# Layer-0 modulation tiles share the streaming weight buffers, and the background Vector-engine modulation stream is paced over more steps

A Trainium2 kernel in Tile, reviewed for correctness before it was run.

## The reference

~~~python
import jax, jax.numpy as jnp
from jax import lax
import numpy as np
D_MODEL = 2048
BATCH = 1
SEQ = 256
DEPTH = 4
GRID_W = 64
CTX_LEN = 256
N_MIXERS = 3
D_BRANCH = D_MODEL
NORM_EPS = 1e-6
FOURIER_GROUPS = 8
HEAD_DIM = 64
N_HEADS = D_BRANCH // HEAD_DIM
N_KV_HEADS = 4
GQA_GROUP = N_HEADS // N_KV_HEADS
WINDOW = 128
BLOCK = 128
BAND = 3 * BLOCK
ROPE_BASE = 10000.0
ATTN_SCALE = HEAD_DIM ** -0.5
NEG_INF = -1e30
ATTN_IN = (N_HEADS + 2 * N_KV_HEADS) * HEAD_DIM + D_BRANCH
CONV_WIDTH = 31
N_FOURIER_LAYERS = (DEPTH + 2) // 3
N_ATTN_LAYERS = (DEPTH + 1) // 3
N_CONV_LAYERS = DEPTH // 3
kernel_name = 'hybrid_fourier_window_conformer_dit'
def rms_norm(x, g):
    xf = x.astype(jnp.float32)
    y = xf * lax.rsqrt(jnp.mean(xf * xf, axis=-1, keepdims=True) + NORM_EPS)
    return (y * g.astype(jnp.float32)).astype(x.dtype)
def layer_norm(x, g, b):
    xf = x.astype(jnp.float32)
    mu = jnp.mean(xf, axis=-1, keepdims=True)
    var = jnp.mean(jnp.square(xf - mu), axis=-1, keepdims=True)
    y = (xf - mu) * lax.rsqrt(var + NORM_EPS) * g.astype(jnp.float32) + b.astype(jnp.float32)
    return y.astype(x.dtype)
def ada_modulation(cond, w, b):
    m = jax.nn.silu(cond) @ w + b
    return jnp.split(m, 3, axis=-1)
def axial_rope_tables(n_tokens):
    rows = n_tokens // GRID_W
    row = jnp.repeat(jnp.arange(rows), GRID_W).astype(jnp.float32)
    col = jnp.tile(jnp.arange(GRID_W), rows).astype(jnp.float32)
    quarter = HEAD_DIM // 4
    inv_freq = ROPE_BASE ** (-jnp.arange(quarter, dtype=jnp.float32) / quarter)
    ang_r = row[:, None] * inv_freq[None, :]
    ang_c = col[:, None] * inv_freq[None, :]
    ang = jnp.concatenate([ang_r, ang_r, ang_c, ang_c], axis=-1)
    return jnp.cos(ang), jnp.sin(ang)
def apply_rope(x, cos, sin):
    n = x.shape[1]
    bshape = (1, n) + (1,) * (x.ndim - 3) + (HEAD_DIM,)
    xf = x.astype(jnp.float32)
    xr = xf.reshape(x.shape[:-1] + (2, 2, HEAD_DIM // 4))
    rot = jnp.stack([-xr[..., 1, :], xr[..., 0, :]], axis=-2).reshape(x.shape)
    return (xf * cos.reshape(bshape) + rot * sin.reshape(bshape)).astype(x.dtype)
def fourier_mix(h, w_in, w_out):
    b, n, _ = h.shape
    u, z = jnp.split(h @ w_in, 2, axis=-1)
    ug = u.reshape(b, n, FOURIER_GROUPS, D_BRANCH // FOURIER_GROUPS).astype(jnp.float32)
    mixed = jnp.fft.fft2(ug, axes=(1, 3), norm='ortho').real
    y = mixed.reshape(b, n, D_BRANCH).astype(h.dtype) * jax.nn.silu(z)
    return y @ w_out
def conformer_conv_mix(h, w_in, dw_w, dw_b, ln_g, ln_b, w_out):
    a, a_gate, z = jnp.split(h @ w_in, 3, axis=-1)
    g = a * jax.nn.sigmoid(a_gate)
    pad = CONV_WIDTH // 2
    y = lax.conv_general_dilated(
        g, dw_w[:, None, :].astype(g.dtype), window_strides=(1,),
        padding=[(pad, pad)], dimension_numbers=('NWC', 'WIO', 'NWC'),
        feature_group_count=D_BRANCH) + dw_b
    y = jax.nn.silu(layer_norm(y, ln_g, ln_b))
    return (y * jax.nn.silu(z)) @ w_out
def split_qkvz(h, w_in):
    b, n, _ = h.shape
    proj = h @ w_in
    q_end = N_HEADS * HEAD_DIM
    k_end = q_end + N_KV_HEADS * HEAD_DIM
    v_end = k_end + N_KV_HEADS * HEAD_DIM
    q = proj[..., :q_end].reshape(b, n, N_KV_HEADS, GQA_GROUP, HEAD_DIM)
    k = proj[..., q_end:k_end].reshape(b, n, N_KV_HEADS, HEAD_DIM)
    v = proj[..., k_end:v_end].reshape(b, n, N_KV_HEADS, HEAD_DIM)
    z = proj[..., v_end:]
    return q, k, v, z
def sink_softmax(s, sink):
    s_sink = jnp.broadcast_to(sink[None, :, :, None, None], s.shape[:-1] + (1,))
    p = jax.nn.softmax(jnp.concatenate([s, s_sink], axis=-1), axis=-1)
    return p[..., :-1]
def window_attention_mix(h, hc, w_in, sink, w_out, cos, sin, with_ctx_out):
    b, n, _ = h.shape
    n_ctx = hc.shape[1]
    n_blocks = n // BLOCK
    q, k, v, z = split_qkvz(h, w_in)
    qc, kc, vc, zc = split_qkvz(hc, w_in)
    q = apply_rope(q, cos, sin) * ATTN_SCALE
    k = apply_rope(k, cos, sin)
    sink = sink.reshape(N_KV_HEADS, GQA_GROUP).astype(jnp.float32)
    pad = ((0, 0), (BLOCK, BLOCK), (0, 0), (0, 0))
    kp = jnp.pad(k, pad)
    vp = jnp.pad(v, pad)
    q_off = jnp.arange(BLOCK)[:, None]
    k_off = jnp.arange(BAND)[None, :] - BLOCK
    rel_ok = jnp.abs(q_off - k_off) <= WINDOW
    def block(bi):
        start = bi * BLOCK
        qb = lax.dynamic_slice_in_dim(q, start, BLOCK, axis=1)
        kb = lax.dynamic_slice_in_dim(kp, start, BAND, axis=1)
        vb = lax.dynamic_slice_in_dim(vp, start, BAND, axis=1)
        kpos = start + k_off
        valid = rel_ok & (kpos >= 0) & (kpos < n)
        s_loc = jnp.einsum('bqhgd,bkhd->bhgqk', qb, kb).astype(jnp.float32)
        s_loc = jnp.where(valid, s_loc, NEG_INF)
        s_ctx = jnp.einsum('bqhgd,bkhd->bhgqk', qb, kc).astype(jnp.float32)
        p = sink_softmax(jnp.concatenate([s_loc, s_ctx], axis=-1), sink).astype(v.dtype)
        return (jnp.einsum('bhgqk,bkhd->bqhgd', p[..., :BAND], vb)
                + jnp.einsum('bhgqk,bkhd->bqhgd', p[..., BAND:], vc))
    o = lax.map(block, jnp.arange(n_blocks))
    o = jnp.moveaxis(o, 0, 1).reshape(b, n, D_BRANCH)
    out = (o * jax.nn.silu(z)) @ w_out
    if not with_ctx_out:
        return out, None
    s_c = jnp.einsum('bqhgd,bkhd->bhgqk', qc * ATTN_SCALE, kc).astype(jnp.float32)
    p_c = sink_softmax(s_c, sink).astype(vc.dtype)
    oc = jnp.einsum('bhgqk,bkhd->bqhgd', p_c, vc).reshape(b, n_ctx, D_BRANCH)
    out_c = (oc * jax.nn.silu(zc)) @ w_out
    return out, out_c
def setup_inputs(seed: int = 0) -> dict:
    key = jax.random.key(seed)
    ks = jax.random.split(key, 20)
    f32 = jnp.float32
    def nrm(k, shape, s):
        return jax.random.normal(k, shape, f32) * s
    d, e = D_MODEL, D_BRANCH
    return {
        'x': nrm(ks[0], (BATCH, SEQ, d), 1.0),
        'c': nrm(ks[1], (BATCH, d), 1.0),
        'ctx': nrm(ks[2], (BATCH, CTX_LEN, d), 1.0),
        'c_ctx': nrm(ks[3], (d,), 1.0),
        'norm_g': 1.0 + nrm(ks[4], (DEPTH, d), 0.05),
        'ada_w': nrm(ks[5], (DEPTH, d, 3 * d), 0.5 * d ** -0.5),
        'ada_b': nrm(ks[6], (DEPTH, 3 * d), 0.02),
        'four_w_in': nrm(ks[7], (N_FOURIER_LAYERS, d, 2 * e), d ** -0.5),
        'four_w_out': nrm(ks[8], (N_FOURIER_LAYERS, e, d), e ** -0.5),
        'attn_w_in': nrm(ks[9], (N_ATTN_LAYERS, d, ATTN_IN), d ** -0.5),
        'attn_sink': nrm(ks[10], (N_ATTN_LAYERS, N_HEADS), 0.5),
        'attn_w_out': nrm(ks[11], (N_ATTN_LAYERS, e, d), e ** -0.5),
        'conv_w_in': nrm(ks[12], (N_CONV_LAYERS, d, 3 * e), d ** -0.5),
        'conv_dw_w': nrm(ks[13], (N_CONV_LAYERS, CONV_WIDTH, e), CONV_WIDTH ** -0.5),
        'conv_dw_b': nrm(ks[14], (N_CONV_LAYERS, e), 0.02),
        'conv_ln_g': 1.0 + nrm(ks[15], (N_CONV_LAYERS, e), 0.05),
        'conv_ln_b': nrm(ks[16], (N_CONV_LAYERS, e), 0.02),
        'conv_w_out': nrm(ks[17], (N_CONV_LAYERS, e, d), e ** -0.5),
        'final_g': 1.0 + nrm(ks[18], (d,), 0.05),
    }
def reference(x, c, ctx, c_ctx, norm_g, ada_w, ada_b, four_w_in, four_w_out,
              attn_w_in, attn_sink, attn_w_out, conv_w_in, conv_dw_w, conv_dw_b,
              conv_ln_g, conv_ln_b, conv_w_out, final_g):
    n_tokens = x.shape[1]
    cos, sin = axial_rope_tables(n_tokens)
    for i in range(DEPTH):
        kind, j = i % N_MIXERS, i // N_MIXERS
        with_ctx = i < DEPTH - 1
        shift, scale, gate = ada_modulation(c, ada_w[i], ada_b[i])
        h = rms_norm(x, norm_g[i]) * (1.0 + scale[:, None, :]) + shift[:, None, :]
        shift_c, scale_c, gate_c = ada_modulation(c_ctx, ada_w[i], ada_b[i])
        hc = rms_norm(ctx, norm_g[i]) * (1.0 + scale_c) + shift_c
        if kind == 0:
            o = fourier_mix(h, four_w_in[j], four_w_out[j])
            oc = fourier_mix(hc, four_w_in[j], four_w_out[j]) if with_ctx else None
        elif kind == 1:
            o, oc = window_attention_mix(h, hc, attn_w_in[j], attn_sink[j], attn_w_out[j],
                                         cos, sin, with_ctx)
        else:
            conv_args = (conv_w_in[j], conv_dw_w[j], conv_dw_b[j], conv_ln_g[j],
                         conv_ln_b[j], conv_w_out[j])
            o = conformer_conv_mix(h, *conv_args)
            oc = conformer_conv_mix(hc, *conv_args) if with_ctx else None
        x = x + gate[:, None, :] * o
        if with_ctx:
            ctx = ctx + gate_c * oc
    return rms_norm(x, final_g)
_drawn_inputs = setup_inputs
def setup_inputs(seed=0):
    import zlib
    import numpy as np
    out = dict(_drawn_inputs(seed))
    spreads = {}
    factors = {'ctx': 4.026,
     'norm_g': 3.09,
     'ada_b': 2.86,
     'attn_sink': 64.0,
     'conv_dw_b': 8.0,
     'conv_ln_g': 7.604,
     'conv_ln_b': 25.312}
    for name, (base, spread) in spreads.items():
        noise = np.random.default_rng([zlib.crc32(name.encode()), seed]).standard_normal(out[name].shape)
        drawn = base * np.exp(spread * noise) if base else spread * noise
        out[name] = __import__('jax').numpy.asarray(drawn.astype(out[name].dtype))
    for name, factor in factors.items():
        out[name] = (out[name] * factor).astype(out[name].dtype)
    return out
~~~

## The kernel before

This version passed the check below.

Parts that the change does not touch are left out, as marked.

~~~python
import math
from contextlib import ExitStack
import numpy as np
import concourse.bass as bass
import concourse.tile as tile
from concourse import mybir
from concourse.masks import make_identity
from concourse._compat import with_exitstack
F32 = mybir.dt.float32
F32R = mybir.dt.float32r
BF16 = mybir.dt.bfloat16
AF = mybir.ActivationFunctionType
ALU = mybir.AluOpType
AX = mybir.AxisListType
PSUM = bass.MemoryType.PSUM
P = 128
D = 2048
KT = D // P
EPS = 1e-6
TAPS = 31
PAD = TAPS // 2
SPLIT_PRIO = 300
A0U = 7.5
T0U = 6.5
T0O = 9
T1 = 14.25
T1O = 18.25
T2 = 21
T2Z = 21
T2O = 24
T3S = 24.5
SA = 22
SV = 26
SV1 = 28
SV2 = 22
LASTK = 1
WI = 5
OWN = 1
BS = 3
BS3 = 0
JZ = 8
A0Z = 2
PB1 = 0
PB1O = 0
PB2 = 0
CSP = 15
T0A = 1
LNW = 4
RP = 300
RP2 = 0
FH = 300
FJ = 3
FK = 0
NS1 = 2
TZ = 3
AWB = 4
RB = 4
TB = 3
CH = 300
HPK = 6
RES = 200
ZG = 23
F3 = 2, 3, 6, 8
NORM = 3, 4
@with_exitstack
def dit_kernel(ctx: ExitStack, tc: tile.TileContext, x, c, ctxt, c_ctx, norm_g, ada_w, ada_b,
               four_w_in, four_w_out, attn_w_in, attn_sink, attn_w_out, conv_w_in, conv_dw_w,
               conv_dw_b, conv_ln_g, conv_ln_b, conv_w_out, final_g, dft, rope, maskc, out):
    nc = tc.nc
    mm = nc.tensor.matmul
    cp = ctx.enter_context(tc.tile_pool(name="cp", bufs=1))
    wp = ctx.enter_context(tc.tile_pool(name="wp", bufs=1))
    ps_rs = ctx.enter_context(tc.tile_pool(name="ps_rs", bufs=1, space=PSUM))
    def rs_bank(n="rsb"):
        return ps_rs.tile([P, 512], F32, tag="rs", name=nm(n))
    def pool(st, name, space=None):
        kw = {} if space is None else {"space": space}
        return st.enter_context(tc.tile_pool(name=name, bufs=1, reuse_waits="tile", **kw))
# ... lines 79 to 82 left out
    def tmp(shape=(P, 512), dt=F32):
        return wp.tile(list(shape), dt, tag="tmp", bufs=TB, name=nm("tmp"))
    ident = cp.tile([P, P], F32, name="ident")
    make_identity(nc, ident)
    ones = cp.tile([P, P], F32, name="ones")
    nc.vector.memset(ones[:], 1.0)
    eps_t = cp.tile([P, 1], F32, name="eps_t")
    nc.vector.memset(eps_t[:], EPS)
    sel = cp.tile([P, 2], F32, name="sel")
    for o in range(2):
        nc.vector.tensor_reduce(sel[:, o:o + 1], ident[:, o:o + 97:32], axis=AX.X, op=ALU.add)
    sel8 = cp.tile([P, 8], F32, name="sel8")
    nc.vector.tensor_copy(sel8[:].rearrange("p (g o) -> p g o", g=4),
                          ident[:].rearrange("p (g r) -> p g r", g=4)[:, :, 0:2])
    csil = cp.tile([P, KT, 2], F32, name="csil")
    adabT = cp.tile([P, 192], F32, name="adabT")
    ngT = cp.tile([P, 64], F32, name="ngT")
    colT = cp.tile([P, 64], F32, name="colT")
    modc = [cp.tile([P, 48, 2 if l < 2 else 1], F32, name=f"modc{l}") for l in range(4)]
    def rows_T(dst, srcs, q=nc.scalar):
        n = sum(s.shape[0] for s in srcs)
        t = tmp((P, P))
        o = 0
        for s in srcs:
            q.dma_start(t[o:o + s.shape[0], :], s)
            o += s.shape[0]
        pt = rs_bank("rt")
        nc.tensor.transpose(pt[:, :n], t[:n, :], ident[:n, :n])
        if dst is not None:
            nc.vector.tensor_copy(dst, pt[:, :n])
        return pt
    def w_rows(w, k0, c0, n=2):
        return w[k0 * P:(k0 + n) * P, c0:c0 + 512].rearrange("(k p) c -> p k c", p=P)
    def w_pairs(w, g, c0):
        return w[g * 256:(g + 1) * 256, c0:c0 + 512].rearrange("(p e) c -> p e c", e=2)
    wbox = [None, None, 0, None, 0]
    every = [0, 0]
    def w_piece(src, deint=False, lo_eng=None, n=2, prio=SPLIT_PRIO):
        pl, nb = wbox[0], 2
        if wbox[3] is not None:
            wbox[4] += 1
            if wbox[4] % 3 == 1:
                pl, nb = wbox[3], 1
        raw = pl.tile([P, 2, 512], F32, tag="raw", bufs=nb, name=nm("raw"))
        if isinstance(src, list):
            for b, v in enumerate(src):
                nc.sync.dma_start(raw[:, :, b * 256:(b + 1) * 256], v)
        else:
            nc.sync.dma_start(raw[:, 0:n, :], src)
        pl, nb = wbox[0], 2
        if wbox[1] is not None:
            wbox[2] += 1
            if wbox[2] % 3 == 1:
                pl, nb = wbox[1], 1
        hi = pl.tile([P, 2, 512], F32R, tag="whi", bufs=nb, name=nm("whi"))
        lo = pl.tile([P, 2, 512], F32R, tag="wlo", bufs=nb, name=nm("wlo"))
# ... lines 139 to 144 left out
        eng = lo_eng or nc.vector
        if every[0] and lo_eng is None:
            every[1] += 1
            if every[1] % every[0] == 0:
                eng = nc.gpsimd
        with tc.high_priority(offset=prio):
            parts = n if eng is nc.vector else 1
            h = iv.shape[1] // parts
            for a in range(parts):
                c = slice(a * h, (a + 1) * h)
# ... lines 155 to 157 left out
    def gemm_T(outs, piece, rhs, kts, pump=None, span=(0, KT), n=2, narrow=None):
        for i, kt in enumerate(kts):
            whi, wlo = piece(kt)
            for ci, (o, first) in enumerate(outs):
                for k in range(n):
                    hh, hl = rhs(kt + k)
                    a, b = whi[:, k, ci * P:(ci + 1) * P], wlo[:, k, ci * P:(ci + 1) * P]
                    st = first and kt + k == span[0]
                    mm(o, a, hh, start=st, stop=False, skip_group_check=True)
                    mm(o[:, :narrow] if narrow else o, a, hl, start=False, stop=False, skip_group_check=True)
                    mm(o, b, hh, start=False, stop=kt + k == span[1] - 1, skip_group_check=True)
            if pump:
                pump()
    def outs4(banks):
        return [(b[:], True) for b in banks]
    def outs2(banks):
        return [(b[:, 256 * h:256 * h + 256], h == 0) for b in banks for h in range(2)]
    def gemm_N(accs, piece, lhs, kts, pump=None):
        for i, kt in enumerate(kts):
            whi, wlo = piece(kt)
            for m, acc in enumerate(accs):
                for k in range(2):
                    hh, hl = lhs(kt + k, m)
                    st = kt + k == 0
                    mm(acc[:], hh, whi[:, k, :], start=st, stop=False)
                    mm(acc[:], hh, wlo[:, k, :], start=False, stop=False)
                    mm(acc[:], hl, whi[:, k, :], start=False, stop=kt + k == KT - 1)
            if pump:
                pump()
    def ada_tiles(k, n, j, pl, pa):
        w = 2 * P * n
        for q in range(4):
            if j == 0 and q > 1:
                aw = wp.tile([P, D // 2], F32, tag="aw", bufs=AWB, name=nm("aw"))[:].rearrange("p (k c) -> p k c", k=4)
            else:
                aw = pl.tile([P, 4, 512], F32, tag="aw", bufs=2, name=nm("aw"))
            for i in range(2):
                c0 = (1 - i) * D + P * k
                nc.sync.dma_start(aw[:, :, i * P * n:(i + 1) * P * n],
                                  ada_w[0, q * 512:(q + 1) * 512, c0:c0 + P * n].rearrange("(k p) c -> p k c", p=P))
            for g in range(4):
                cs = csil[:, 4 * q + g, :] if q else csil0[:, g, :]
                mm(pa[32 * g:32 * g + cs.shape[-1], :w], cs, aw[:, g, :w],
                   start=q == 0, stop=q == 3, skip_group_check=True)
            if q < 3:
                yield
        with tc.high_priority(offset=FH if j < FJ else 0):
            a = tmp()
            nc.scalar.copy(a[:, :w], pa[:, :w])
            for i in range(2 * n):
                mm(pa[:, 2 * i:2 * i + 2], a[:, i * P:(i + 1) * P], sel[:], start=True, stop=True)
            for i, c0 in enumerate((16 + k, k)):
                dst = modc[0][:, c0:c0 + n, :]
                nc.vector.tensor_add(dst, pa[:, 2 * n * i:2 * n * (i + 1)].rearrange("p (k o) -> p k o", o=2),
                                     adabT[:, c0:c0 + n].unsqueeze(2).to_broadcast([P, n, 2]))
                if i == 0:
                    nc.vector.scalar_tensor_tensor(dst, dst, 1.0, ngT[:, k:k + n].unsqueeze(2).to_broadcast([P, n, 2]),
                                                   op0=ALU.add, op1=ALU.mult)
        yield
    def ada_group(l, s, st):
        pa = acc = None
        for kt in range(KT):
            aw = st.get(l, s, kt)
            if st.pe:
                fp = pa is None
                if fp:
                    pa = psa_box[0].tile([P, 512], F32, tag="ada", name=nm("pa"))
                cs = csil[:, kt, :]
                if fp:
                    cs = wp.tile([P, 40], F32, tag="cpad", name="cpad")[:, :32]
                    nc.vector.memset(cs, 0.0)
                    nc.vector.tensor_copy(cs[:, 0:2], csil[:, kt, :])
                for g in range(4):
                    mm(pa[32 * g:32 * g + cs.shape[-1], :], cs, aw[g // 2][:, 512 * (g % 2):512 * (g % 2) + 512],
                       start=fp, stop=kt == KT - 1, skip_group_check=True)
            else:
                cc = csil[:, kt, 0:1]
                fd = acc is None
                if fd:
                    acc = cp.tile([P, D], F32, tag="adacc", name=nm("adacc"))
                w = D // 2
                for i in range(2):
                    cs = slice(w * i, w * i + w)
                    if fd:
                        ins = nc.vector.tensor_scalar(acc[:, cs], aw[i][:], cc, None, op0=ALU.mult)
                    else:
                        ins = nc.vector.scalar_tensor_tensor(acc[:, cs], aw[i][:], cc, acc[:, cs],
                                                             op0=ALU.mult, op1=ALU.add)
                    if ada_v.behind is not None:
                        tc.add_manual_dep(ins.ins, ada_v.behind.ins.name,
                                          mybir.DependencyInfo(mybir.DependencyClass.NoSync, mybir.DependencyReason.DATA),
                                          reason="the start of a layer goes first")
                        ada_v.behind = None
            yield
        no = 2 if acc is None else 1
        if acc is not None:
            fp = pa is None
            if fp:
                pa = rs_bank("pa")
            for g in range(4):
                mm(pa[32 * g:32 * g + 32, :], ones[:, :32], acc[:, 512 * g:512 * g + 512],
                   start=fp, stop=True, skip_group_check=True)
        a = tmp()
        nc.scalar.copy(a[:], pa[:])
        for j in range(4):
            mm(pa[:, 8 * j:8 * j + 8], a[:, j * P:(j + 1) * P], sel8[:], start=True, stop=True, skip_group_check=True)
        no = min(no, 2 if l < 2 else 1)
        dst = modc[l][:, 16 * s:16 * s + 16, 0:no]
        c0 = 48 * l + 16 * s
        for o in range(no):
            dv = modc[l][:, 16 * s:16 * s + 16, o].rearrange("p (g j) -> p g j", g=4)
            nc.vector.tensor_add(dv, pa[:, :32].rearrange("p (j g o) -> p g j o", g=4, o=2)[:, :, :, o],
                                 adabT[:, c0:c0 + 16].rearrange("p (g j) -> p g j", g=4))
        if s == 1:
            g = ngT[:, 16 * l:16 * l + 16].unsqueeze(2).to_broadcast([P, 16, no])
# ... lines 273 to 275 left out
    class Stream:
# ... lines 277 to 280 left out
        def get(self, l, s, kt):
            aw = []
            for h in range(2):
                t = wp.tile([P, D // 2], F32, tag="aw", bufs=AWB, name=nm("aw"))
                c0 = s * D + h * (D // 2)
                nc.sync.dma_start(t[:], ada_w[l, kt * P:(kt + 1) * P, c0:c0 + D // 2])
                aw.append(t)
            return aw
        def run(self):
            for l, s in self.todo:
                yield from ada_group(l, s, self)
        def pump(self, k):
            self.credit += k
            while self.credit >= 1 and self.done < KT * len(self.todo):
                self.credit -= 1
                self.close()
# ... lines 297 to 299 left out
        def close(self):
            if self.open:
                next(self.it)
                self.open = False
        def plan(self, quarters, steps):
            self.rate = max(0.0, (4 * quarters - self.done) / steps)
            self.goal = 4 * quarters
        def step(self):
# ... lines 308 to 311 left out
        def until(self, l, s):
            need = KT * (self.todo.index((l, s)) + 1)
            self.credit = 0.0
            self.pump(max(0, need - self.done))
            if self.done == need:
                self.close()
    ada_a = Stream(True, [(0, 2), (1, 0), (1, 1)])
    ada_v = Stream(False, [(1, 2)] + [(l, s) for l in (2, 3) for s in range(3)])
    def shift(l, kt, o):
        return modc[l][:, kt, o:o + 1]
# ... lines 322 to 325 left out
    def rstd_bc(sc, tag="ss", first=None, keep=False):
        r = wp.tile([P, 4], F32, tag="rcol", bufs=2, name=nm("rcol"))
# ... lines 328 to 338 left out
        rs = cp.tile([P, 256], F32, tag=tag, name=nm("rstd"))
        nc.scalar.copy(rs[:], pt[:, :256])
        return rs
    class Stats:
        def __init__(self, tag="ss", eng=None, late=False):
            self.k, self.tag, self.eng, self.late = 0, tag, eng or nc.vector, late
            self.ss = cp.tile([P, 256], F32, tag=tag, name=nm("ss"))
            self.last = []
        def add(self, src, out=None):
            if self.k == 0 or self.k >= KT - LASTK:
# ... lines 349 to 351 left out
            if self.k >= KT - LASTK:
                self.last.append(dst)
            elif self.k:
                self.eng.tensor_add(self.ss[:], self.ss[:], dst[:, :256])
# ... lines 356 to 363 left out
        def flush(self):
            self.pt = rs_bank("pss")
            for i, t in enumerate([self.ss] + self.last):
                self.col(t, i == 0, i == len(self.last))
        def col(self, t, first=None, stop=None):
            first = self.k == KT - LASTK if first is None else first
            stop = self.k == KT if stop is None else stop
            for m in range(2):
                mm(self.pt[:, m:m + 1], t[:, m * P:(m + 1) * P], ones[:, 0:1],
                   start=first and m == 0, stop=stop, skip_group_check=True)
        def cols(self):
            return self.pt
        def rstd(self, first=None, keep=False):
            return rstd_bc(self.cols()[:, 0:2], self.tag, first, keep)
    def sqrt_table(s):
        t = wp.tile([P, 4], F32, tag="rcol", bufs=2, name=nm("warm"))
        nc.scalar.activation(t[:, 0:1], s, AF.Sqrt)
    built = [None]
    def build_h(xt, rs, l, kt, o, hh, hl):
        t = tmp()
        n = xt.shape[-1]
        nc.vector.scalar_tensor_tensor(t[:, :n], xt, scale(l, kt, o), rs, op0=ALU.mult, op1=ALU.mult)
        nc.scalar.activation(hh, t[:, :n], AF.Identity, bias=shift(l, kt, o), scale=1.0)
# ... lines 387 to 389 left out
    WX = 258
    def new_hx(kt, w=256):
        t = hxp.tile([P, 528 if w == WX else 512], F32R, tag=f"hx{kt}", name=nm("hx"))
        hx[kt] = t[:, 0:w], t[:, 272:528] if w == WX else t[:, 256:512]
        return hx[kt][0][:, 0:256], hx[kt][1]
    class Deferred:
        def __init__(self, l):
            self.l, self.rs, self.done = l, None, 0
            t = wp.tile([P, 40], F32, tag="cpad", name=nm("sh"))
# ... lines 399 to 410 left out
        def norm(self, st):
            with tc.high_priority(offset=CH):
                st.flush()
                r = wp.tile([P, 4], F32, tag="rcol", bufs=2, name=nm("rcol"))
# ... lines 415 to 420 left out
            with tc.high_priority(offset=CH):
                self.prs = rs_bank("prs")
                mm(self.prs[:, :256], ones[:], dg[:, :256], start=True, stop=True)
                self.rs = cp.tile([P, 256], F32, tag="ss", name=nm("rstd"))
# ... lines 425 to 437 left out
    def boundary(st, l, hold=False):
# ... lines 439 to 443 left out
        with tc.high_priority(offset=CH):
            rs = st.rstd(first)
            for kt in range(2, HPK):
                build(kt, rs[:])
        ada_v.behind = built[0]
        if hold:
            yield
# ... lines 451 to 455 left out
    xT = [cp.tile([P, 256], F32, name=f"xT{k}") for k in range(KT)]
    def load_dft(pl):
        raw = tmp()
        raw2 = tmp()
        hi = pl.tile([P, 896], F32R, name=nm("dfth"))
        lo = pl.tile([P, 896], F32R, name=nm("dftl"))
# ... lines 462 to 465 left out
    def fourier_u(accs, tabs, wk, psd, ys, w, dtag):
# ... lines 467 to 469 left out
        u2 = [wk.tile([P, 512], F32, tag=f"u{m}", name=nm("u")) for m in range(len(accs) - 2)]
        for t, b in zip(u2, accs[2:]):
            nc.scalar.copy(t[:], b[:])
        for s in range(w // 256):
            if s:
                us = split_r(u2)
            bs = [psd.tile([P, 512], F32, tag=dtag, bufs=2, name=nm("pb")) for _ in range(2)]
            for g in range(2):
                yield
                for p in range(2):
                    cs = slice(g * 256 + p * P, g * 256 + p * P + P)
                    o = bs[p][:, 256 * g:256 * g + 256]
                    for m, (uh, ul) in enumerate(us):
                        mm(o, uh[:, cs], tm[0][m], start=m == 0, stop=False)
                        mm(o, uh[:, cs], tm[1][m], start=False, stop=False)
                        mm(o, ul[:, cs], tm[0][m], start=False, stop=m == 1)
            t2 = tmp()
            nc.scalar.copy(t2[:], bs[1][:])
# ... lines 488 to 494 left out
            for e, (bh, bl) in enumerate(bsp):
                if e:
                    yield
                pm = psd.tile([P, 512], F32, tag=dtag, bufs=2, name=nm("pm"))
                for q, ks in enumerate((slice(0, 258), slice(258, 512))):
                    tq = slice(e * 256 + q * P, e * 256 + q * P + P)
                    mm(pm[:, ks], th[:, tq], bh[:, ks], start=True, stop=False)
# ... lines 502 to 513 left out
    def split_r(ts, own=True):
        out = []
        for i, t in enumerate(ts):
            h, o = [rbox[0].tile([P, 512], F32R, tag="r", bufs=RB, name=nm("r")) if own or not i
# ... lines 518 to 539 left out
    hxp = ctx.enter_context(tc.tile_pool(name="hxp", bufs=1, reuse_waits="tile"))
# ... lines 541 to 544 left out
    cT = [pc_.tile([P, 2, 256], F32, tag=f"cT{k}", name=f"cT{k}") for k in range(8)]
# ... lines 546 to 551 left out
    csil0 = aw0.tile([P, 4, 32], F32, name="csil0")
# ... lines 553 to 556 left out
    pcs = rows_T(None, [c.rearrange("o (k p) -> (o k) p", p=P),
                        c_ctx.rearrange("(k p) -> k p", p=P)], nc.sync)
    nc.scalar.activation(csil[:], pcs[:, :32].rearrange("p (o k) -> p k o", o=2), AF.Silu)
    nc.vector.tensor_copy(csil0[:, :, 0:2], csil[:, 0:4, :])
    steps = [(k, 1) for k in range(NS1)] + [(k, 2) for k in range(NS1, KT, 2)]
    def ada_start(j):
        return ada_tiles(*steps[j], j, aw0, psa_box[0].tile([P, 512], F32, tag="ada", name=nm("pa")))
    nat = [[], []]
    ssn = aw0.tile([P, 16], F32, name="ssn")
    ssc = aw0.tile([P, 4], F32, name="ssc")
    def load_nat(s, src, w, tags):
        for q in range(D // w):
            for m in range(2):
                t = hp.tile([P, w], F32, tag=tags[2 * q + m], name=nm("nat"))
                nc.sync.dma_start(t[:], src[0, m * P:(m + 1) * P, q * w:(q + 1) * w])
                nat[s].append(t)
    def to_channels(s, w):
        for i, t in enumerate(nat[s]):
            q, m = i // 2, i % 2
            for h in range(w // 512):
                o = 4 * (2 * s + m) + q * (w // 512) + h
                nc.scalar.activation(sq[o % 8][:], t[:, h * 512:(h + 1) * 512], AF.Square,
                                     accum_out=ssn[:, o:o + 1])
            if s == 0 and i == 1:
                sqrt_table(ssn[:, 0:1])
            if m:
                for kk in range(w // 256):
                    pt = psA.tile([P, 512], F32, tag="acc", bufs=4, name=nm("pxt"))
# ... lines 585 to 600 left out
    sq = [hxp.tile([P, 512], F32, tag=f"hx{8 + i}", name=nm("sq")) for i in range(8)]
# ... lines 602 to 613 left out
    h0 = [(hxp.tile([P, 512], F32R, tag=f"hx{k}", name=nm("hh")),
           hp.tile([P, 512], F32R, tag=f"hl{k}", name=nm("hl"))) for k in range(KT)]
    ys = [hp.tile([P, 2, 512], F32, tag=f"y{g}", name=f"y0_{g}") for g in range(8)]
# ... lines 617 to 621 left out
        for kt in range(steps[j][0], sum(steps[j])):
            for o in os:
                build_h(cTk(kt) if o else xT[kt][:], rs[o][:], 0, kt, o,
                        *(t[:, 256 * o:256 * o + 256] for t in h0[kt]))
    nxt = ada_start(1)
    for o in range(2):
        if o:
            rs[1] = to_channels(1, 512)
        cs = slice(256 * o, 256 * o + 256)
        with tc.high_priority(offset=CH):
            h_start(0, (o,))
        for cg in range(4):
            if cg % 2:
                next(nxt)
            banks = [psA.tile([P, 512], F32, tag="acc", bufs=4, name=nm("accz")) for _ in range(2)]
            for ci, (oo, first) in enumerate(outs2(banks)):
                hh, hl = (t[:, cs] for t in h0[0])
                a, b = (t[:, cg % 2, ci * P:(ci + 1) * P] for t in w0[cg // 2])
                mm(oo, a, hh, start=first, stop=False, skip_group_check=True)
                mm(oo, a, hl, start=False, stop=False, skip_group_check=True)
                mm(oo, b, hh, start=False, stop=True, skip_group_check=True)
            for i, b in enumerate(banks):
                nc.scalar.copy(ys[2 * cg + i][:, :, cs], b[:].rearrange("p (k n) -> p k n", k=2))
    rows_T(colT[:], [conv_dw_b.rearrange("o (k p) -> (o k) p", p=P),
                     conv_ln_g.rearrange("o (k p) -> (o k) p", p=P),
                     conv_ln_b.rearrange("o (k p) -> (o k) p", p=P),
                     final_g.rearrange("(k p) -> k p", p=P)])
    h_start(1)
    last = len(steps) - 1
    ada_v.plan(TZ, max(1, 4 * (last + 1 - JZ) - 4))
    ada_a.plan(A0Z, 4)
    for j, (k0, n) in enumerate(steps):
        if j == 0:
            continue
        nxt = ada_start(j + 1) if j < last else None
        for cg in range(4):
            if nxt:
                next(nxt)
                if cg == 3:
                    h_start(j + 1)
            accs = [psA.tile([P, 512], F32, tag="acc", bufs=4, name=nm("accz")) for _ in range(4)]
            gemm_T(outs4(accs), lambda kt: w_piece(w_rows(wi, kt, D + cg * 512, n), deint=True, n=n), rhs0, (k0,),
                   span=(k0, k0 + n), n=n)
            if j >= JZ:
                ada_v.step()
            if j == last:
                ada_a.step()
            for ci in range(4):
                y = ys[2 * cg + ci // 2][:, ci % 2, :]
                nc.vector.tensor_add(y, accs[ci][:], y)
                if j == last:
                    nc.scalar.activation(y, y, AF.Silu)
    def pump0():
        between.step(2 if between.n < BS else 1)
        ada_a.step()
        ada_v.step()
    ada_a.plan(A0U, 32)
    ada_v.plan(T0U, 32)
    stp.close()
    wk = pool(l0, "wk0")
    tabs = load_dft(wk)
    rbox[0] = wk
    yh = [None] * KT
    def split_y0(kt):
        yh[kt] = (hxp.tile([P, 512], F32R, tag=f"hx{kt}", name=nm("yh")),
                  hp.tile([P, 512], F32R, tag=f"hl{kt}", name=nm("yl")))
        split(yh[kt][0][:], yh[kt][1][:], ys[kt // 2][:, kt % 2, :])
    done = [0]
    def pump3():
        pump0()
        while done[0] < min(8, 2 * cnt3[0]):
            split_y0(done[0])
            done[0] += 1
        cnt3[0] += 1
    cnt3 = [0]
    for cg in range(4):
        accs = [psA.tile([P, 512], F32, tag="acc", bufs=4, name=nm("accu")) for _ in range(4)]
# ... lines 699 to 710 left out
    while done[0] < 12:
        split_y0(done[0])
        done[0] += 1
    ada_a.until(0, 2)
    ada_a.plan(12, SA)
    ada_v.plan(T0O, SV)
    st, stc = Stats(), Stats("ssc")
    def res0(accs, cg, o):
# ... lines 719 to 724 left out
    for cg in range(4):
        accs = [psA.tile([P, 512], F32, tag="acc", bufs=4, name=nm("acco")) for _ in range(4)]
# ... lines 727 to 731 left out
        if cg == 3:
            sqrt_table(st.ss[:, 0:1])
            tail = {kt: piece(kt) for kt in range(KT - 4, KT, 2)}
            for o in range(2):
                cs = slice(256 * o, 256 * o + 256)
                gemm_T([(b[:, cs], False) for b in accs], tail.get,
                       lambda kt: (yh[kt][0][:, cs], yh[kt][1][:, cs]), range(KT - 4, KT, 2))
                res0(accs, cg, o)
                if o == 0:
                    ada_a.until(1, 1)
                    bnd = boundary(st, 1, True)
                    next(bnd)
# ... lines 744 to 752 left out
    hc = [hp.tile([P, 2, 2, 256], F32R, tag=f"hc{k}", name=f"hc{k}") for k in range(8)]
# ... lines 754 to 759 left out
    ropet = wk.tile([P, 2, 2, 2, 64], F32, name="ropet")
# ... lines 761 to 763 left out
    maskb = wk.tile([P, 2, P], BF16, name="maskb")
    nc.vector.tensor_copy(maskb[:], mraw[:, :256].rearrange("p (m k) -> p m k", m=2))
    identb = wk.tile([P, P], BF16, name="identb")
    nc.vector.tensor_copy(identb[:], ident[:])
    sk1 = wk.tile([1, 32], F32, name="sk1")
# ... lines 769 to 785 left out
    psS = pool(at, "psS1", PSUM)
    pump1 = ada_v.step
    every[:] = PB1, 0
    ada_v.plan(T1, 56)
    def accA(n):
        return psA.tile([P, 512], F32, tag="acc", bufs=3, name=nm(n))
    def psT(n):
        return psS.tile([P, 512], F32, tag="t", name=nm(n))
    def psSS(n):
        return psS.tile([P, 512], F32, tag="s", bufs=2, name=nm(n))
    nsink = wk.tile([P, 32], F32, name="nsink")
    kTh = [wk.tile([P, 512], F32R, name=f"kTh{g}") for g in range(4)]
    kTl = [wk.tile([P, 512], F32R, name=f"kTl{g}") for g in range(4)]
    vt = [wk.tile([P, 256], F32, tag=f"v{m}", name=f"v{m}") for m in range(4)]
    def do_q(g):
# ... lines 801 to 803 left out
        for m in range(2):
# ... lines 805 to 807 left out
            t = wk.tile([P, 8, 2, 64], F32R, tag="qs", bufs=2, name=nm("qs"))
# ... lines 809 to 811 left out
        for i in range(4):
# ... lines 813 to 818 left out
            t = wk.tile([P, 512], F32R, tag="qT", bufs=4, name=nm("qT"))
# ... lines 820 to 822 left out
    def do_kv():
# ... lines 824 to 828 left out
        accs = [accA("acckv"), psSS("acckv"), psSS("acckv"), psS.tile([P, 512], F32, tag="o", name="acckv")]
        gemm_N(accs, lambda kt: w_piece(w_rows(wi, kt, D)), lhs1, range(0, KT, 2))
        for m in range(4):
# ... lines 832 to 838 left out
            kd = wk.tile([P, 2, 4, 2, 64], F32R, tag="qs", bufs=2, name=nm("kd"))
# ... lines 840 to 853 left out
    def do_attn(g, qT):
        es, nmx, rsum = [], [], []
        for m in range(2):
            nmx.append(wk.tile([P, 8], F32, tag="nmx", bufs=4, name=nm("nmx")))
            rsum.append(wk.tile([P, 8], F32, tag="rsum", bufs=4, name=nm("rsum")))
        for i in range(4):
            pTs = []
            for h in (2 * i, 2 * i + 1):
                pT = hp.tile([P, 4, 2, P], F32, tag=f"hc{npt[0] % 8}", name=nm("pT"))
                npt[0] += 1
                pTs.append(pT)
                for m in range(2):
# ... lines 866 to 871 left out
                    nx = nmx[m][:, h:h + 1]
                    nc.vector.tensor_reduce(nx, s[:], axis=AX.X, op=ALU.max, negate=True)
                    nc.vector.tensor_tensor(nx, nx, nsink[:, 8 * g + h:8 * g + h + 1], op=ALU.min)
                    pe = wk.tile([P, 512], F32, tag="pe", bufs=2, name=nm("pe"))
# ... lines 876 to 881 left out
            po = psS.tile([P, 512], F32, tag="o", name=nm("po"))
# ... lines 883 to 888 left out
            for m in range(2):
                e = wk.tile([P, 2], F32, tag="es", bufs=4, name=nm("es"))
# ... lines 891 to 894 left out
                eb = wk.tile([P, 2, 64], F32, tag="eb", bufs=2, name=nm("eb"))
# ... lines 896 to 898 left out
            rb = wk.tile([P, 256], F32, tag="rb", bufs=2, name=nm("rb"))
            nc.scalar.copy(rb[:], po[:, 256:])
            j = 4 * g + i
            if j % 2 == 0:
                on[j // 2] = pc_.tile([P, 2, 256], F32, tag=f"cT{j // 2}", name=nm("on"))
# ... lines 904 to 913 left out
    for g in range(4):
        accs = [accA("accz") for _ in range(2)]
        gemm_T(outs2(accs), lambda kt: w_piece(w_rows(wi, kt, 2560 + g * 512)), rhsx, range(0, KT, 2), pump1)
        for i in range(2):
# ... lines 918 to 921 left out
            t = hp.tile([P, 2, 512], F32R, tag=f"hc{2 * g + i}", name=nm("yh1"))
# ... lines 923 to 928 left out
    def acc2(s, n=2):
        return [psA.tile([P, 512], F32, tag="acc", bufs=4, name=nm(s)) for _ in range(n)]
    def out_proj(l, piece, rhs, pmp, after, nxt=None):
# ... lines 932 to 936 left out
        for g, q in order:
            if q == 0:
                banks[g] = acc2("acco")
            if (g, q) == (6, 0) and nxt:
                dfr = nxt()
            if (g, q) == (7, 0) and not nxt:
                sqrt_table(st.ss[:, 0:1])
            whi, wlo = piece(q, g)
            for b in range(2):
                for k in range(2):
                    kt = 4 * q + 2 * b + k
                    for ci, o in enumerate(banks[g]):
                        cs = slice(256 * b + ci * P, 256 * b + ci * P + P)
                        mm(o[:], whi[:, k, cs], rhs(kt), start=kt == 0, stop=False, skip_group_check=True)
                        mm(o[:, :256], wlo[:, k, cs], rhs(kt)[:, :256], start=False, stop=kt == KT - 1,
                           skip_group_check=True)
            pmp()
# ... lines 954 to 956 left out
            if q == 3:
                for ci, o in enumerate(banks.pop(g)):
                    kt = 2 * g + ci
                    with tc.high_priority(offset=RES):
# ... lines 961 to 979 left out
    def first_chunk(dfr, st, banks, piece, pump):
# ... lines 981 to 990 left out
        gemm_T([(b[:, 0:WX], True) for b in banks], piece, dfr.rhs, range(0, KT, 2), pm, narrow=256)
    ada_v.until(1, 2)
    ada_v.plan(T1O, SV1)
    if not PB1O:
        every[0] = 0
    st = out_proj(1, o_rows(attn_w_out[0]), lambda kt: yh[kt // 2][:, kt % 2, :], pump1, None)
    ada_v.until(2, 1)
    list(boundary(st, 2))
    every[0] = 0
# ... lines 1000 to 1007 left out
    NP = 256 + 2 * PAD
    gp = [wk.tile([P, NP], F32, tag=f"gp{i}", name=f"gp{i}") for i in range(4)]
    for t in gp:
        nc.gpsimd.memset(t[:], 0.0)
    cv = [wk.tile([P, 256], F32, tag=f"cv{k}", name=f"cv{k}") for k in range(KT)]
    csum = wk.tile([P, 256], F32, name="csum")
    dwT = wk.tile([P, KT, 32], F32, name="dwT")
    def load_dw():
        for i in range(4):
            t = tmp((TAPS, 512))
            nc.scalar.dma_start(t[:TAPS, :], conv_dw_w[0, :, i * 512:(i + 1) * 512])
            pt = psD.tile([P, 512], F32, tag="cv", bufs=2, name=nm("pdw"))
# ... lines 1020 to 1024 left out
    def lo_eng():
        cnt[0] += 1
        return nc.vector if cnt[0] <= PB2 else nc.gpsimd
    ada_v.pe = True
    ada_v.plan(T2, 64)
    pump2 = ada_v.step
    def piece_ga(kt, cg):
        return w_piece([wi[kt * P:(kt + 2) * P, c0:c0 + 256].rearrange("(k p) c -> p k c", p=P)
                        for c0 in (cg * 256, D + cg * 256)], lo_eng=lo_eng())
    for cg in range(8):
        accs = acc2("accg")
        sa = wk.tile([P, 512], F32, tag="sa", bufs=2, name=nm("sa"))
        sg = wk.tile([P, 512], F32, tag="sg", bufs=2, name=nm("sg"))
# ... lines 1038 to 1042 left out
        for ci in range(2):
# ... lines 1044 to 1046 left out
            pv = psD.tile([P, 512], F32, tag="cv", bufs=2, name=nm("pv"))
# ... lines 1048 to 1063 left out
    def ln_part():
        for _ in range(LNW):
            yield
        pmean = psD.tile([P, 512], F32, tag="cv", bufs=2, name="pmean")
        mm(pmean[:, :256], ones[:], csum[:], start=True, stop=True)
        nc.scalar.mul(pmean[:, :256], pmean[:, :256], 1.0 / D)
        psq = psD.tile([P, 512], F32, tag="cv", bufs=2, name="psq")
# ... lines 1071 to 1079 left out
        for kt in range(KT):
            while kt >= len(zall):
                yield
            nc.vector.tensor_mul(cv[kt][:], cv[kt][:], rs2)
# ... lines 1084 to 1087 left out
            if kt % 2:
                yield
    ada_v.pe = False
    ada_v.plan(T2Z, 32)
    yh = [hp.tile([P, 2, 256], F32R, tag=f"yh{k}", name=f"yh2_{k}") for k in range(KT)]
    zall = []
# ... lines 1094 to 1096 left out
    LNP = 0
    for cg in range(4):
# ... lines 1099 to 1101 left out
        for i in range(2):
            zt = wk.tile([P, 512], F32, tag="zt", bufs=8, name=nm("zt"))
# ... lines 1104 to 1107 left out
    between.finish()
    ada_v.plan(T2O, SV2)
    def nxt3():
        ada_v.until(3, 1)
        ada_v.plan(T3S, 8)
        return Deferred(3)
    st, dfr = out_proj(2, o_rows(conv_w_out[0]), lambda kt: yh[kt][:].rearrange("p a n -> p (a n)"), pump2, None, nxt3)
# ... lines 1115 to 1121 left out
    ys = [hp.tile([P, 2, 256], F32, tag=f"y{g}", name=f"y3_{g}") for g in range(8)]
    yh = [hp.tile([P, 2, 256], F32R, tag=f"yh{k}", name=f"yh3_{k}") for k in range(KT)]
    ada_v.plan(28, 60)
    rbox[0] = wk
    def pump5():
        between.n += 1
        if between.n in F3:
            next(between.it, None)
        ada_v.step()
    def pump5u():
        ada_v.step()
        dfr.build(2)
    def split_y3(cg):
# ... lines 1135 to 1137 left out
    for cg in range(4):
# ... lines 1139 to 1146 left out
        else:
            banks = acc2("accz") + [psD.tile([P, 512], F32, tag="cv", bufs=2, name=nm("accz")) for _ in range(2)]
            first_chunk(dfr, st, banks, piece_z, pump5)
            for i, b in enumerate(banks):
                dfr.leave(ys[i // 2][:, i % 2, :], b, AF.Silu, i)
        accs = acc2("accu")
        gemm_N(accs, lambda kt: w_piece(w_rows(wi, kt, cg * 512)),
               lambda kt, m: (hx[kt][0][:, m * P:(m + 1) * P], hx[kt][1][:, m * P:(m + 1) * P]),
               range(0, KT, 2), pump5u if cg == 0 else ada_v.step)
        between.put(fourier_u(accs, tabs, wk, psD, ys[2 * cg:2 * cg + 2], 256, "cv"))
    ada_v.until(3, 2)
    cnt3 = [0]
    def pump6():
# ... lines 1160 to 1163 left out
    onat = [[wk.tile([P, 512], F32, name=f"on{m}_{q}") for q in range(4)] for m in range(2)]
    xg = {}
    def fin(kt):
        t = wk.tile([P, 256], F32, tag="xg", bufs=5, name=nm("xg"))
        nc.scalar.mul(t[:], xT[kt][:], colT[:, 48 + kt:49 + kt])
        xg[kt] = t
        if kt % 4 == 3:
            for m in range(2):
                pt = psD.tile([P, 512], F32, tag="cv", bufs=2, name=nm("pfin"))
# ... lines 1173 to 1176 left out
    rf = wk.tile([P, 2], F32, name="rf")
    nc.scalar.activation(rf[:], st.cols()[:, 0:2], AF.Sqrt, bias=eps_t[:], scale=1.0 / D)
    nc.vector.reciprocal(rf[:], rf[:])
    for q in range(4):
        for m in range(2):
            nc.vector.tensor_scalar(onat[m][q][:], onat[m][q][:], rf[:, m:m + 1], None, op0=ALU.mult)
            nc.sync.dma_start(out[0, m * P:(m + 1) * P, q * 512:(q + 1) * 512], onat[m][q][:])
    l3.close()
    xs.close()
    wst.close()
def _dft():
    n = np.arange(128, dtype=np.float64)[:, None]
    s = np.arange(128, dtype=np.float64)[None, :]
    w = 2.0 * np.pi / 256.0
    cs = [(np.cos(w * n * (2 * s + e)), np.sin(w * n * (2 * s + e))) for e in range(2)]
    parts = [t for ct in cs for t in ct]
    parts += [cs[0][0][:, :65], cs[0][1][:, 1:64], cs[1][0][:, :64], cs[1][1][:, :64], -cs[1][0][:, :64], -cs[1][1][:, :64]]
    return np.ascontiguousarray((np.concatenate(parts, axis=1) / 16.0).astype(np.float32))
def _rope():
# ... lines 1196 to 1202 left out
    sgn = np.tile(np.repeat(np.array([-1.0, 1.0], np.float32), 16), 2)[None, :]
# ... lines 1204 to 1213 left out
_INS = ['x', 'c', 'ctx', 'c_ctx', 'norm_g', 'ada_w', 'ada_b', 'four_w_in', 'four_w_out', 'attn_w_in',
        'attn_sink', 'attn_w_out', 'conv_w_in', 'conv_dw_w', 'conv_dw_b', 'conv_ln_g', 'conv_ln_b',
        'conv_w_out', 'final_g']
_OUTS = [((1, 256, 2048), 'float32')]
def kernel(**inputs):
# ... lines 1219 to 1224 left out
    for name, a in data.items():
        arrays[f"in_{name}_dram"] = a
        args.append(nc.dram_tensor(f"in_{name}_dram", a.shape, mybir.dt.from_np(a.dtype), kind="ExternalInput").ap())
    for i, (shape, dtype) in enumerate(_OUTS):
        dt = mybir.dt.from_np(np.dtype(dtype))
        args.append(nc.dram_tensor(f"out_{i}_dram", shape, dt, kind="ExternalOutput").ap())
    with tile.TileContext(nc) as tc:
        dit_kernel(tc, *args)
    r = _run(nc, [arrays], core_ids=[0])
    got = tuple(r.results[0][f"out_{i}_dram"] for i in range(len(_OUTS)))
    return got[0]
~~~

## The change

In the first layer, the later half of each modulation tile's weights is to load into the four shared `aw` buffers of `wp`, not just for step 0. The setup pool's two large `aw` buffers are then left to the first two quarters, so loads can run further ahead. When a step covers two channel tiles, each quarter is split over two shared buffers of two row groups each. The Vector-engine stream for the later layers' modulation starts at step 2 instead of step 8 and is spread evenly, and the TensorE stream's pacing is written in terms of its own start step.

~~~diff
--- before.py
+++ after.py
@@ -37,9 +37,10 @@
 WI = 5
 OWN = 1
 BS = 3
 BS3 = 0
-JZ = 8
+JZ = 2
+JA = 8
 A0Z = 2
 PB1 = 0
 PB1O = 0
 PB2 = 0
@@ -186,19 +187,23 @@
                 pump()
     def ada_tiles(k, n, j, pl, pa):
         w = 2 * P * n
         for q in range(4):
-            if j == 0 and q > 1:
-                aw = wp.tile([P, D // 2], F32, tag="aw", bufs=AWB, name=nm("aw"))[:].rearrange("p (k c) -> p k c", k=4)
+            if q > 1:
+                aws = [wp.tile([P, D // 2], F32, tag="aw", bufs=AWB, name=nm("aw"))[:]
+                       .rearrange("p (k c) -> p k c", k=4 // n) for _ in range(n)]
             else:
-                aw = pl.tile([P, 4, 512], F32, tag="aw", bufs=2, name=nm("aw"))
-            for i in range(2):
-                c0 = (1 - i) * D + P * k
-                nc.sync.dma_start(aw[:, :, i * P * n:(i + 1) * P * n],
-                                  ada_w[0, q * 512:(q + 1) * 512, c0:c0 + P * n].rearrange("(k p) c -> p k c", p=P))
+                aws = [pl.tile([P, 4, 512], F32, tag="aw", bufs=2, name=nm("aw"))[:]]
+            r = 4 // len(aws)
+            for h, aw in enumerate(aws):
+                for i in range(2):
+                    c0 = (1 - i) * D + P * k
+                    r0 = q * 512 + h * r * P
+                    nc.sync.dma_start(aw[:, :, i * P * n:(i + 1) * P * n],
+                                      ada_w[0, r0:r0 + r * P, c0:c0 + P * n].rearrange("(k p) c -> p k c", p=P))
             for g in range(4):
                 cs = csil[:, 4 * q + g, :] if q else csil0[:, g, :]
-                mm(pa[32 * g:32 * g + cs.shape[-1], :w], cs, aw[:, g, :w],
+                mm(pa[32 * g:32 * g + cs.shape[-1], :w], cs, aws[g // r][:, g % r, :w],
                    start=q == 0, stop=q == 3, skip_group_check=True)
             if q < 3:
                 yield
         with tc.high_priority(offset=FH if j < FJ else 0):
@@ -647,10 +652,10 @@
                      conv_ln_b.rearrange("o (k p) -> (o k) p", p=P),
                      final_g.rearrange("(k p) -> k p", p=P)])
     h_start(1)
     last = len(steps) - 1
-    ada_v.plan(TZ, max(1, 4 * (last + 1 - JZ) - 4))
-    ada_a.plan(A0Z, 4)
+    ada_v.plan(TZ, 4 * (last + 1 - JZ) - 2)
+    ada_a.plan(A0Z, 4 * (last + 1 - JA) - 2)
     for j, (k0, n) in enumerate(steps):
         if j == 0:
             continue
         nxt = ada_start(j + 1) if j < last else None
@@ -663,9 +668,9 @@
             gemm_T(outs4(accs), lambda kt: w_piece(w_rows(wi, kt, D + cg * 512, n), deint=True, n=n), rhs0, (k0,),
                    span=(k0, k0 + n), n=n)
             if j >= JZ:
                 ada_v.step()
-            if j == last:
+            if j >= JA:
                 ada_a.step()
             for ci in range(4):
                 y = ys[2 * cg + ci // 2][:, ci % 2, :]
                 nc.vector.tensor_add(y, accs[ci][:], y)
~~~

## The check

The check is the build for the chip, then a run in the instruction-level simulator with its race detector on. The run must end, and the outputs must be finite and agree with the reference within bounds. The ways it can end:

A. it passes
B. a data race: two accesses to the same memory (SBUF, PSUM or DRAM) that nothing orders, a PSUM bank conflict among them
C. a semaphore race: a wait that different increments can meet, or an increment or clear that is not ordered with a wait and can change what the wait sees
D. deadlock or hang: instructions wait on each other for ever, whether the build finds the cycle, the simulator stops, or the run times out
E. NaN or inf turns up in an output or on the way
F. wrong values: finite, but they differ from the reference by more than the check allows
G. a read of memory that was never written or still holds another tile's data, or an access out of bounds
H. the build refuses the kernel: no space, an operand or instruction that the hardware rules do not allow, or a check of the builder such as low-precision accumulation
I. the chip stops the program with an error

## The review, before the run

**Geometry of the new tiles.** `steps` has `NS1 = 2` entries of `n = 1` and seven of `n = 2`, so nine entries and `last = 8`.
- For `q > 1, n = 1`, there is one `[P, 1024]` tile viewed as `k=4`, c=256. Here `r = 4` and `w = 256`. The two DMAs write columns 0:128 and 128:256, so the tile is full. This equals the old step-0 path.
- For `n = 2`, there are two tiles viewed as `k=2`, c=512. Here `r = 2` and `w = 512`. The DMAs write 0:256 and 256:512 of both row groups, so each tile is full.
- For `q <= 1`, there is one `[P,4,512]` tile as before. With `n = 1` only `:256` is written and only `:w = 256` is read.

No unwritten byte is read.

**Row pairing.** `r0 = q * 512 + h * r * P` gives rows (4q + 2h)·128 onward for `n = 2`. The matmul reads `aws[g // r][:, g % r, :w]`. For g = 2 that is tile 1, group 0, which holds rows (4q+2)·128. The stationary operand is `csil[:, 4 * q + g, :]`, so weights and condition match. Source and destination DMA shapes are both `[128, r, P*n]`. The order of accumulation is unchanged.

**Slots of `aw` in `wp` (four).** This deserves the least trust, because three producers now interleave: `ada_tiles`, `ada_v.get` and `ada_a.get`.
- `ada_tiles` writes at most two tiles, and its four matmuls read them before the `yield`.
- `Stream.get` writes two tiles, and `ada_group` reads both before its `yield`.

In code order no `aw` tile stays live across a yield, so at most two are live against four slots. First writes in a tag follow code order, so the earliest unscheduled write always finds a free slot. There is no slot cycle. Reuse after a PE or DVE read is an ordinary tile release.

**PSUM tag `ada`.** A TensorE stream running during `ada_tiles` would hold a second bank of this tag. `JA = 8` equals `last`, where `nxt` is `None`. Each `ada_tiles` yields four times and is advanced four times in the step before, so its bank is finished in code order before `ada_a` writes its own. This is as before.

**`ada_v` starting at step 2.** It is not in PE mode, so it uses only `adacc`, `aw` and `csil`. `adacc` has one user. The plan is 12 pieces over 4·7 − 2 = 26 steps, with 28 calls made. Twelve is below `KT = 16`, so the group does not close here and `rs_bank` is not taken. `ada_v.behind` is set only in a later boundary. A rounding remainder in the credit would only move a piece to a later call, and `ada_v.until(1, 2)` completes this first group.

**`ada_a` pacing.** `plan(2, 2)` gives rate 4 and goal 8. The old `ada_v` plan had rate 12 with four calls, so the body of `step`, which is not shown, must already stop at the goal. Even an overrun would be legal, since `ada_a.until(0, 2)` follows. Both divisors are positive (26 and 2).

**Accumulation flags.** `start=q == 0` falls on each quadrant's first matmul. The Trainium skill's PSUM page says the written bits clear per bank and quadrant, so the four `g` groups stay independent. The 32-wide `csil0` still writes the padded partitions at q = 0.

**Space and legality.** No new tag or larger tile appears, and `AWB` stays 4. The matmul width is at most 512, one bank.

**Numerics.** The values and summation order are unchanged; only the timing moves.

**Names.** `h`, `r` and `aws` do not collide with later uses in `ada_tiles`. `k=4 // n` is a keyword to `rearrange` and leaves the parameter `k` intact.

Chances: A 92%, B 1%, C 1%, D 2%, E 0.5%, F 1%, G 1%, H 1%, I 0.5%.

Forecast: A

## The result

The version passed the check. It also gave the right result on a Trainium2 chip.

## An earlier try

An earlier version of this change deadlocked:

~~~text
DeadlockException: Deadlock detected!
Tile cpad_3171 (needed by I-3172, InstMemset from kernel.py::233) is waiting for a slot of tag 'cpad' (without tag= or offset=, a tile's tag is its name) of pool 'wp' (bufs=1); all of that tag's slots are held by cpad_1805.
Tile pa_362_1804 (needed by I-1808, InstMatmult from kernel.py::236) is waiting for a slot of tag 'ada' of pool 'psada0' (bufs=1); all of that tag's slots are held by pa_341_1703.
Tile aw_374_1874 (needed by I-1876, InstDMACopy from kernel.py::201) is waiting for a slot of tag 'aw' of pool 'wp' (bufs=4); all of that tag's slots are held by aw_360_1800, aw_361_1802, aw_372_1862, aw_373_1864.
Tile whi_420_2088 (needed by I-2090, InstTensorCopy from kernel.py::156) is waiting for a slot of tag 'whi' of pool 'wA' (bufs=2); all of that tag's slots are held by whi_399_1977, whi_409_2032.
Tile raw_446_2223 (needed by I-2224, InstDMACopy from kernel.py::132) is waiting for a slot of tag 'raw' of pool 'wA' (bufs=2); all of that tag's slots are held by raw_419_2086, raw_435_2169.
If the tiles on a line above must be live at the same time, raise bufs= for their tag or give some of them another tag.
[cut]
~~~

From that version to this one:

~~~diff
--- before.py
+++ after.py
@@ -33,19 +33,19 @@
 SV = 26
 SV1 = 28
 SV2 = 22
 LASTK = 1
 WI = 5
 OWN = 1
 BS = 3
 BS3 = 0
 JZ = 2
-JA = 6
+JA = 8
 A0Z = 2
 PB1 = 0
 PB1O = 0
 PB2 = 0
 CSP = 15
 T0A = 1
 LNW = 4
 RP = 300
 RP2 = 0
~~~

## Which parts matter

Each of these was run through the same check:

- the change without its part at lines 190 to 200 (from `if j == 0 and q > 1:`) of the kernel before: passed the check
- the change without its part at lines 651 to 652 (from `ada_v.plan(TZ, max(1, 4 * (last + 1 - JZ) - 4))`) of the kernel before: passed the check

## Why

**The result.** The check passed, and the chip gave the right result.

**The one-slot bank and its order.** Tag `ada` of pool `psada0` has `bufs=1`. Two producers use it.
- `ada_start(j + 1)` makes its tile at the top of step j. It writes it first at the first `next(nxt)` and reads it last in the fourth, after q = 3.
- `ada_group` in PE mode makes its own `pa` and keeps it for a whole group of 16 pieces.

With `JA = 8` and `last = 8`, `ada_a.step()` first runs where `nxt` is `None`. The last `ada_tiles` has had its four `next` calls in step 7. So `ada_a`'s bank waits only for work that is earlier in code order.

**The slip that broke it.** The earlier try differs only in `JA = 6`.
- Line 201 there is the load in `ada_tiles`. Lines 233 and 236 are the memset and the matmul in `ada_group`.
- In code order `pa_341_1703` comes first, opened by `ada_tiles`. `ada_group` follows with `aw_360_1800`, `aw_361_1802` and `pa_362_1804`. Then come `aw_372_1862` and `aw_373_1864`, and last `aw_374_1874`, a load of `ada_tiles`.
- The plan was 8 pieces over 4·3 − 2 = 10 steps, a rate of 0.8. If `step` adds the rate as credit, step 6 issues `ada_a` pieces after cg 1 and cg 2.
- Nine names lie between 362 and 372. That fits two `aws` for q = 2, four `accz` and one raw/whi/wlo triple. So `aw_374` is q = 3, in cg 3.

The later tile `pa_362` waits for the earlier `pa_341`. That bank cannot be released until q = 3 has been multiplied and read. The q = 3 load, later still, waits for an `aw` slot in `wp`. All four are held by `ada_a`'s two pieces, whose matmuls wait for `pa_362`. The circle is closed. The `whi` and `raw` lines are further waits in the same report, and `cpad_3171` belongs to a later group's start.

**Why `ada_v` does not close this circle.** `ada_v` now takes `aw` pairs from step 2, between quarters of `ada_tiles`. Its readers are Vector instructions on `adacc`, which need no `ada` bank, so its pairs can drain without that bank. At 12 pieces, below 16, its first group does not reach `rs_bank` in this loop.

**Data.** For `n = 2`, tile h holds rows `r0 = q * 512 + h * r * P`. The matmul reads `aws[g // r][:, g % r, :w]` against `csil[:, 4 * q + g, :]`, so group g meets its own rows. Using g in place of `g % r` would step outside the two-group tile (not run).

**The parts.** Leaving out lines 190 to 200 passed, and so did leaving out lines 651 to 652. With `JA = 8`, neither the shared tiles nor the new divisors are needed for a pass.

**Not settled.** `JA = 6` with the old `aw` tiles, with more `aw` slots or with two `ada` banks was not run, nor was `JA = 7`. The message shows both resources in the circle, but no run shows either one to be enough alone. The body of `step` is not printed, so the trip count above rests on the names fitting it.

## On a chip

The check's race detector looks for unordered accesses, PSUM bank conflicts among them, but the real timing of loads and queues is left open. The Trainium skill's PSUM page says a bank collision on the chip raises an error and can leave wrong data. The reported right result on a Trainium2 chip answers the numbers for that run. Nothing shown tells whether the new pacing is faster.

## The review in hindsight

The forecast was right. The deciding step was the PSUM paragraph: "`JA = 8` equals `last`, where `nxt` is `None`", with the count of four yields against four `next` calls. The earlier try supports this: with `JA = 6`, where `ada_tiles` still had its bank open when `ada_a` started, the build deadlocked.

There is one real flaw. The `aw` paragraph says "In code order no `aw` tile stays live across a yield, so at most two are live against four slots" and concludes "There is no slot cycle". The first of these sentences is just as true at `JA = 6`, where four `aw` tiles were held at once. Their loads had been issued while the matmuls that read them waited for another tag's slot.

Code-order liveness in one tag is therefore not enough. Each tile's reader must also be able to run without a slot that some later load of the same tag has to free, or the waiting loads must not come to hold all of that tag's slots. Here that needs the bank argument, which the review made only afterwards and did not tie back to `aw`. It called `aw` the least trusted place, while the join of `aw` and `ada` was the point.

It also said that a TensorE stream running beside `ada_tiles` "would hold a second bank of this tag", without asking how many banks the tag has. That pool's creation is not printed. The deadlock message gives `bufs=1`.

## What to carry to other kernels

When two producers are moved onto one shared tag, check every other slot their readers need, not just how many tiles of that tag are live in code order. A load that is already issued keeps its slot while its reader waits for a bank. If the bank's present owner still needs a load from the same shared tag, and such waiting loads come to hold all of that tag's slots, the two tags close a circle. When a start step or pace constant moves, look for a tile of a one-slot tag that is still open at the new place.
